# A change to a kernel

A Trainium2 kernel in raw Bass. Each change is traced through the code before it is run; then its result is given, and at the end why.

## The inputs

From the reference program:

~~~python
D_MODEL = 1024
BATCH = 1
SEQ = 512
DEPTH = 1
HGRN_EXPAND = 128
HGRN_WIDTH = D_MODEL
HGRN_HEADS = HGRN_WIDTH // HGRN_EXPAND
HGRN_HEAD_V = HGRN_WIDTH // HGRN_HEADS
HGRN_CHUNK = 16
POOL_WINDOWS = (2, 4, 8, 16)
POOL_GROUPS = len(POOL_WINDOWS)
POOL_WIDTH = D_MODEL
POOL_GROUP_DIM = POOL_WIDTH // POOL_GROUPS
D_FF = 4 * D_MODEL
IN_COLS = 4 * HGRN_WIDTH + POOL_WIDTH + 2 * D_MODEL
DEEPNORM_ALPHA = (2.0 * DEPTH) ** 0.25
DEEPNORM_BETA = (8.0 * DEPTH) ** -0.25
LN_EPS = 1e-5
RMS_EPS = 1e-6
DEPTH_2 = 2
HEAD_DIM = 64
FOX_HEADS = 8
RET_HEADS = 8
FOX_WIDTH = FOX_HEADS * HEAD_DIM
RET_WIDTH = RET_HEADS * HEAD_DIM
EVEN_MIX_WIDTH = FOX_WIDTH + RET_WIDTH
FOX_Q_BLOCK = 128
RET_CHUNK = 128
EVEN_SIZES = (FOX_WIDTH, FOX_WIDTH, FOX_WIDTH, FOX_HEADS, RET_WIDTH, RET_WIDTH, RET_WIDTH, EVEN_MIX_WIDTH)
EVEN_IN = sum(EVEN_SIZES)
EVEN_SPLITS = tuple(int(v) for v in np.cumsum(EVEN_SIZES)[:-1])
NSA_HEADS = 16
NSA_KV_GROUPS = 4
N_BRANCH = 3
CMP_BLOCK = 32
def setup_inputs(seed=0):
    out = dict(first_inputs(seed))
    for name, value in second_inputs(seed + 1).items():
        if name != "x":
            out[name + "_2"] = value
    return out
def setup_inputs(seed=0):
    import zlib
    import numpy as np
    out = dict(_drawn_inputs(seed))
    spreads = {}
    factors = {'lb_logits': 5.079,
     'hgrn_norm_g': 6.294,
     'pool_scale': 3.667,
     'even_b_f_2': 41.875,
     'even_gn_g_2': 2.906,
     'odd_norm_g_2': 3.447,
     'odd_b_gate_2': 7.003,
     'odd_pe_k_2': 8.0,
     'odd_pe_v_2': 3.591}
    for name, (base, spread) in spreads.items():
        noise = np.random.default_rng([zlib.crc32(name.encode()), seed]).standard_normal(out[name].shape)
        drawn = base * np.exp(spread * noise) if base else spread * noise
        out[name] = __import__('jax').numpy.asarray(drawn.astype(out[name].dtype))
    for name, factor in factors.items():
        out[name] = (out[name] * factor).astype(out[name].dtype)
    return out
~~~

## The kernel

This version passes the check below. Parts that the changes do not touch are left out, as marked.

~~~python
from contextlib import ExitStack
import numpy as np
import concourse.bass as bass
from concourse import mybir
F32 = mybir.dt.float32
U32 = mybir.dt.uint32
F16 = mybir.dt.float16
ALU = mybir.AluOpType
ACT = mybir.ActivationFunctionType
AX_X = mybir.AxisListType.X
RMAX = bass.bass_isa.ReduceOp.max
P = 128
SEQ = 512
# ... lines 14 to 16 left out
SLOTW = 256
NSLOT = 3
NHIGH = 2
# ... lines 20 to 22 left out
HEADS_H = 8
CH = 16
D_FF = 4 * DM
HD = 64
# ... lines 27 to 29 left out
LN_EPS = 1e-5
RMS_EPS = 1e-6
GN_EPS = 1e-5
ALPHA = 2.0 ** 0.25
BIG = 1e30
def constants():
# ... lines 36 to 60 left out
    c["eps"] = np.tile(np.array([LN_EPS, RMS_EPS, GN_EPS, 1.0], np.float32), (P, 1))
# ... lines 62 to 75 left out
def build(nc, a, out):
# ... lines 77 to 79 left out
    with ctx:
# ... lines 81 to 90 left out
        scr = sb("scr", [P, 6, SEQ])
# ... lines 92 to 97 left out
        segment = sb("segment", [P, SEQ])
        edge = sb("edge", [P, 4, CH])
        lbl = sb("lbl", [P, 2, 8])
        lbt = sb("lbt", [P, 5, 8])
# ... lines 102 to 107 left out
        eps = sb("eps", [P, 4])
        stat = sb("stat", [P, TT, 20])
        segdec = sb("segdec", [P, 4, 32])
# ... lines 111 to 117 left out
        ps = [ctx.enter_context(nc.psum_tensor(f"bank{i}", [P, SEQ], F32)) for i in range(8)]
        SA, SB = ps[0:4], ps[4:8]
        block = ctx.enter_context(nc.Block())
        stream = []
        def cols(w, c0, n=SLOTW):
            return w[:, c0:c0 + n].rearrange("(k p) n -> p k n", p=P)
        def add(key, w, c0, n, tiles=2):
            for i, c in enumerate(range(0, n, SLOTW)):
                m = min(SLOTW, n - c)
                stream.append((key, cols(w, c0 + c, m), m, tiles * (i + 1)))
        W = a["w_in"][0]
        add("pool", W, 4096, 1024)
        add("gb", W, 6144, 1024)
        stream.append(("wp", a["w_pool"][0].rearrange("g (k p) d -> p (g k) d", p=P), SLOTW, 8))
# ... lines 132 to 139 stand in the diff
            add(f"up{b}", a["w_up"][0], 1024 * b, 1024)
            add(f"dn{b}", a["w_down"][0][1024 * b:1024 * b + 1024, :], 0, 1024, 4)
        W = a["even_w_in_2"][0]
        add("qf", W, 0, 512)
        add("kf", W, 512, 512)
        add("vf", W, 1024, 512, 4)
        add("fl", W, 1536, 8, 1)
        add("qr", W, 1544, 512)
        add("kr", W, 2056, 512)
        add("vr", W, 2568, 512, 4)
        add("ze", W, 3080, 1024)
        add("oe", a["even_w_out_2"][0], 0, 1024, 4)
        W = a["odd_w_in_2"][0]
        add("kc", W, 1024, 256)
        add("vc", W, 1280, 256)
# ... lines 155 to 165 left out
        SPLIT = {"pool", "gb", "f", "q", "v", "og", "ga", "wa", "up0", "up1", "up2", "up3", "qf", "kf", "vf", "fl", "qr",
                 "kr", "vr", "ze", "kc", "vc", "ks", "kw", "vs", "vw", "gl", "qo", "zo"}
        split_slots = [i for i, (key, *_) in enumerate(stream) if key in SPLIT]
        NSPLIT = len(split_slots)
# ... lines 170 to 172 left out
        INPUTS = ("tr0", "gated", "ln1", "rms_e", "rms_o")
        xexp = sb("xexp", [P, 8])
        xsc = sb("xsc", [P, 8])
        xinv = sb("xinv", [P, 8])
        xmax = sb("xmax", [P, 4])
        invq = sb("invq", [P, 12])
        def input_of(i):
            key = stream[i][0]
            if key in ("pool", "gb", "f", "q", "v", "og", "ga"):
# ... lines 182 to 190 stand in the diff
        QSLOTS = {key: at for key, at in (("q", 0), ("qf", 4), ("qo", 6))}
        def undo_q(key, slot):
            c = QSLOTS[key] + slot
            return invq[:, c:c + 1]
        def halves(x):
# ... lines 196 to 200 left out
        x_in = [sem(f"x_in{t}") for t in range(TT)]
        act_chain = sem("act_chain")
        dve_chain = sem("dve_chain")
        S = {}
        mm_done, act_read, dve_read = sem("mm_done"), sem("act_read"), sem("dve_read")
# ... lines 206 to 217 stand in the diff
            (dve_read, "_ev", [("tr0", 8), ("wp", 8), ("q", 8), ("wa", 8), ("o1", 16), ("ln1", 8),
                               *[x for x in mlp if x[0][0] == "d"], ("rms_e", 8), ("qr", 4),
                               ("kr", 4), ("ze", 8), ("oe", 16), ("rms_o", 8), ("gl", 4), ("zo", 8), ("oo", 16)]),
        ):
            n = 0
# ... lines 223 to 225 left out
        def s_(name):
            if name in counted:
                return counted[name][0]
            if name not in S:
                S[name] = sem(name)
            return S[name]
        def n_(name, n):
            return n + (counted[name][1] if name in counted else 0)
        def counter():
            counts = {}
            def own(s):
                counts[s] = counts.get(s, 0) + 1
                return counts[s]
# ... lines 239 to 264 left out
        pooledT, mixT, kT, qT, vslab, gateT = slab
        xhalves = halves(xT[:, :, :])
        ghalves = halves(gateT[:, :, :])
# ... lines 268 to 315 left out
        def _(sp):
# ... lines 317 to 320 left out
            for i, (_, src, n, _) in enumerate(stream):
                if i >= NSLOT:
                    key, _, _, results = stream[i - NSLOT]
                    sp.wait_ge(s_(key + "_mm"), n_(key + "_mm", results))
                sp.dma_start(wring[:, i % NSLOT, :, 0:n], src).then_inc(w_in[i % NSLOT], 16)
        @block.gpsimd
        def _(pool):
            def load_gain(name):
                dst, src = gain[name]
                pool.dma_start(dst, src.to_broadcast([P, DM]).rearrange("p (a n) -> p a n", a=2)).then_inc(s_(name + "_gain"), 16)
            pool.wait_ge(s_("x_max"), 1)
            pool.partition_all_reduce(xexp[:, 0:1], xmax[:, 0:1], P, RMAX).then_inc(s_("x_all"), 1)
            for n in range(NSPLIT):
                if n == 2:
                    pool.wait_ge(s_("x_max"), 2)
                    pool.partition_all_reduce(xexp[:, 1:2], xmax[:, 1:2], P, RMAX).then_inc(s_("x_all"), 1)
                if n == split_index("wa", 1):
                    pool.wait_ge(s_("hg_o"), 8)
                    for t in range(TT):
                        pool.dma_start(res[:, t, :], a["x"][0, t * P:(t + 1) * P, :]).then_inc(s_("x_again"), 16)
                    load_gain("ln1")
                    load_gain("ln1_b")
                if n == split_index("up0", 3):
                    pool.wait_ge(s_("ln1_y"), TT)
                    load_gain("ln2")
                    load_gain("ln2_b")
                    pool.wait_ge(s_("o1_mm"), n_("o1_mm", 16))
                    load_gain("rms_e")
                    pool.dma_start(slab[3][:, :, :], cd["decay"].rearrange("p (l n) -> p l n", l=8)).then_inc(s_("decay_in"), 16)
                    pool.dma_start(sel, cd["sel"].rearrange("p (l n) -> p l n", l=8)).then_inc(s_("decay_in"), 16)
                if n == split_index("kc"):
# ... lines 352 to 375 left out
        def _(pe):
            at = [0]
            def slot(key):
                i = at[0]
                assert stream[i][0] == key, (stream[i][0], key)
                at[0] += 1
                if key in SPLIT:
                    n = split_slots.index(i)
                    pe.wait_ge(s_("w_low"), n + 1)
                    return whigh[:, n % NHIGH, :, :], low_of(i)
                pe.wait_ge(w_in[i % NSLOT], 16 * (i // NSLOT + 1))
                return wring[:, i % NSLOT, :, :]
            def feat_tile(name, w, wcol, src, bank, width=P):
                (wh, wl), (xh, xl) = w, src
                for k in range(KC):
                    pe.matmul(bank, wh[:, k, wcol:wcol + width], xh[:, k, :], start=k == 0, stop=False)
                    pe.matmul(bank, wh[:, k, wcol:wcol + width], xl[:, k, :], start=False, stop=False)
                    mm = pe.matmul(bank, wl[:, k, wcol:wcol + width], xh[:, k, :], start=False, stop=k == KC - 1)
                mm.then_inc(s_(name + "_mm"), 1)
            def feat(name, nm, src, banks):
                for n in range(nm):
                    if n >= 4:
                        pe.wait_ge(s_(name + "_ev"), n_(name + "_ev", n - 3))
                    if n % 2 == 0:
                        w = slot(name)
                    feat_tile(name, w, n % 2 * P, src, banks[n % 4][:, :])
            def tok(name, nslots, src, banks, width=SLOTW):
                for s in range(nslots):
                    w = slot(name)
                    for t in range(TT):
                        n = s * TT + t
                        if n >= 4:
                            pe.wait_ge(s_(name + "_ev"), n_(name + "_ev", n - 3))
                        bank, tt = banks[n % 4][:, 0:width], slice(t * P, (t + 1) * P)
# ... lines 410 to 417 left out
                        mm.then_inc(s_(name + "_mm"), 1)
            def turn(name, src, banks):
                for t in range(TT):
# ... lines 421 to 424 left out
                    for h in range(2):
                        n = 2 * t + h
                        if n >= 4:
                            pe.wait_ge(s_(name + "_ev"), n_(name + "_ev", n - 3))
# ... lines 429 to 431 left out
                        mm.then_inc(s_(name + "_mm"), 1)
            def hgrn_scores(h):
                b = h % 2
                K = [side[:, 9 * b + i, :] for i in range(5)]
                Q = [qT[:, h, :]] + [side[:, 9 * b + 5 + i, :] for i in range(4)]
                for i in range(6):
                    r = 6 * h + i
                    if r >= 4:
                        h0, i0 = divmod(r - 4, 6)
                        if i0 < 3:
                            pe.wait_ge(s_("hg_evd"), 3 * h0 + i0 + 1)
                        else:
                            pe.wait_ge(s_("hg_eva"), 3 * h0 + i0 - 2)
                    bank = SA[r % 4]
                    pe.wait_ge(s_("hg_lv"), 6 * h + min(i + 1, 5) + (i >= 4))
# ... lines 447 to 459 left out
            def hgrn_pv(h):
                pe.wait_ge(s_("hg_evd"), 3 * h + 3)
                pe.wait_ge(s_("hg_eva"), 3 * h + 3)
                if h >= 1:
                    pe.wait_ge(s_("hg_o"), h)
                for j in range(TT):
                    mm = pe.matmul(SB[0][:, j * P:], vtok[:, j, h * P:(h + 1) * P],
                                   prob[:, 4 * (h % 2) + j, j * P:], start=j == 0, stop=j == TT - 1)
                mm.then_inc(s_("hg_pv"), 1)
# ... lines 469 to 473 left out
            def attention(A):
                n, steps, N = A.name, A.steps, len(A.steps)
                for i in range(N + 5):
                    if i < N:
# ... lines 478 to 485 left out
                        bank = ps[i % 3]
# ... lines 487 to 499 left out
                    if i >= 5 and (i - 5) % 4 == 3:
                        s = i - 5
                        u = s // 4
                        h, b, _ = steps[s]
# ... lines 504 to 506 left out
                        if h % 2 == 0 and b == 0:
                            before = h // 2 - (0 if n == "fox" else 1)
# ... lines 509 to 549 left out
            def compress():
                pe.wait_ge(s_("nsa_in"), NSA_IN)
                for x, name in enumerate(("ck", "cv")):
                    banks = (SA, SB)[x]
                    pe.wait_ge(s_(("kc_ev", "vc_ev")[x]), n_(("kc_ev", "vc_ev")[x], 2))
                    for i in range(2):
# ... lines 556 to 564 left out
                        mm.then_inc(s_(name + "_mm"), 1)
# ... lines 566 to 607 left out
            w = slot("wp")
# ... lines 609 to 616 left out
            pe.wait_ge(s_("gb_ev"), n_("gb_ev", 8))
            feat("f", 8, xhalves, SB)
            pe.wait_ge(s_("wp_ev"), n_("wp_ev", 8))
            feat("q", 8, xhalves, SA)
            pe.wait_ge(s_("f_ev"), n_("f_ev", 8))
            tok("v", 4, xhalves, SB)
# ... lines 623 to 643 stand in the diff
            pe.wait_ge(s_("wa_ev"), n_("wa_ev", 8))
            tok("o1", 4, mixT, SA)
            turn("ln1", res, SB)
            for b in range(4):
                if b == 0:
                    pe.wait_ge(s_("ln1_ev"), n_("ln1_ev", 8))
                    pe.wait_ge(s_("o1_ev"), n_("o1_ev", 16))
                else:
                    pe.wait_ge(s_(f"up{b - 1}_ev"), n_(f"up{b - 1}_ev", 8))
                    pe.wait_ge(s_(f"dn{b - 1}_ev"), n_(f"dn{b - 1}_ev", 16))
                feat(f"up{b}", 8, xhalves, SA)
# ... lines 655 to 657 left out
            turn("rms_e", normed, SA)
# ... lines 659 to 716 left out
        def _(act):
            own = counter()
            def ev(name, n, dst, func=ACT.Copy, bank=None, **kw):
                act.wait_ge(s_(name + "_mm"), n_(name + "_mm", n + 1))
                act.activation(dst, bank, func, **kw).then_inc(s_(name + "_ev"), 1)
                act.wait_ge(s_(name + "_ev"), own(s_(name + "_ev")))
            def turned(name, banks):
                c = INPUTS.index(name)
                act.wait_ge(s_("x_scale"), c + 1)
                for n in range(8):
                    t, h = divmod(n, 2)
                    act.wait_ge(s_(name + "_mm"), n_(name + "_mm", n + 1))
                    act.activation(xhalves[0][:, 4 * h:4 * h + 4, t * P:(t + 1) * P],
                                   banks[n % 4][:, :].rearrange("p (j n) -> p j n", j=4), ACT.Copy,
                                   scale=xsc[:, c:c + 1]).then_inc(s_("x_high"), 1)
            def high(i):
                if i < len(stream) and stream[i][0] in SPLIT:
                    n, m = split_slots.index(i), stream[i][2]
                    if n >= NHIGH:
                        key, _, _, results = stream[split_slots[n - NHIGH]]
                        act.wait_ge(s_(key + "_mm"), n_(key + "_mm", results))
                    act.wait_ge(s_("w_scale"), n + 1)
# ... lines 739 to 745 stand in the diff
                e, sc = (0, 1.0) if kind == "ln" else (1, 1.0 / DM)
                act.activation(v, v, ACT.Ln, bias=eps[:, e:e + 1], scale=sc).then_inc(act_chain, 1)
                act.wait_ge(act_chain, own(act_chain))
                act.activation(v, v, ACT.Exp, scale=-0.5).then_inc(s_(name + "_r"), 1)
                act.wait_ge(s_(name + "_r"), own(s_(name + "_r")))
# ... lines 751 to 757 left out
            turned("tr0", SB)
            high(0)
# ... lines 760 to 767 left out
            for i in (1, 2):
                act.activation(lbt[:, i, :], lbt[:, i, :], ACT.Exp).then_inc(s_("lb_e"), 1)
# ... lines 770 to 775 left out
            for m in range(8):
                if m % 2 == 0:
                    period("f", m // 2)
                ev("f", m, kT[:, m, :], ACT.Sigmoid, bank=SB[m % 4][:, :], scale=undo("f", m // 2))
            for m in range(8):
                if m % 2 == 0:
                    period("q", m // 2)
# ... lines 783 to 785 left out
                act.activation(scr[:, m % 2, :], SA[m % 4][:, :], ACT.Sigmoid, scale=undo("q", m // 2)).then_inc(s_("q_sg"), 1)
                act.wait_ge(s_("q_sg"), own(s_("q_sg")))
            for n in range(16):
                s, t = divmod(n, TT)
                if t == 0:
                    period("v", s)
                ev("v", n, vtok[:, t, s * SLOTW:(s + 1) * SLOTW], bank=SB[n % 4][:, 0:SLOTW], scale=undo("v", s))
# ... lines 793 to 808 stand in the diff
                act.wait_ge(s_("hg_lvl"), r + 1)
                act.wait_ge(s_("hg_evd"), 3 * h + 3)
                if h >= 2:
                    act.wait_ge(s_("hg_pv"), h - 1)
                act.activation(diag(prob[0:64, p0:p0 + 4, :].rearrange("p j n -> p (j n)"), 64, 64), SA[r % 4][0:64, :].rearrange("p (j n) -> p j n", j=4)[:, :, 64:P],
                               ACT.Copy).then_inc(s_("hg_eva"), 1)
                act.wait_ge(s_("hg_eva"), own(s_("hg_eva")))
                act.wait_ge(s_("hg_lvl"), r + 2)
                bank = SA[(r + 1) % 4]
                act.activation(prob[:, p0, P:4 * P], bank[:, 0:3 * P], ACT.Copy)
                act.activation(prob[:, p0 + 2, 3 * P:4 * P], bank[:, 3 * P:4 * P], ACT.Copy).then_inc(s_("hg_eva"), 1)
                act.wait_ge(s_("hg_eva"), own(s_("hg_eva")))
                act.wait_ge(s_("hg_lvl"), r + 3)
                act.activation(prob[:, p0 + 1, 2 * P:4 * P], SA[(r + 2) % 4][:, 0:2 * P], ACT.Copy).then_inc(s_("hg_eva"), 1)
                act.wait_ge(s_("hg_eva"), own(s_("hg_eva")))
            def hgrn_square(h):
                act.wait_ge(s_("hg_pv"), h + 1)
                if h >= 2:
# ... lines 827 to 865 stand in the diff
                period("o1", i)
            for t in range(TT):
                rstd("ln1", "ln", t)
            turned("ln1", SB)
            for b in range(4):
                for m in range(8):
                    if m % 2 == 0:
                        period(f"up{b}", m // 2)
                    if m >= 2 or b > 0:
                        act.wait_ge(s_(f"hid{b}" if m >= 2 else f"hid{b - 1}"), n_(f"hid{b}" if m >= 2 else f"hid{b - 1}", m - 1 if m >= 2 else 7 + m))
                    ev(f"up{b}", m, scr[:, m % 2, :], ACT.Relu, bank=SA[m % 4][:, :], scale=undo(f"up{b}", m // 2))
                for i in range(4):
                    period(f"dn{b}", i)
# ... lines 879 to 899 left out
            ins = act.activation(frow[0], SA[0][0:8, :], ACT.Identity, bias=bf_[:, 0:1], scale=undo("fl", 0)[0:8, :])
            ins.then_inc(s_("fl_ev"), 1)
# ... lines 902 to 905 left out
            act.activation(frow[1], frow[1], ACT.Exp, scale=-1.0).then_inc(act_chain, 1)
            act.wait_ge(act_chain, own(act_chain))
            act.activation(frow[1], frow[1], ACT.Ln, bias=eps[0:8, 3:4]).then_inc(s_("fl_ln"), 1)
# ... lines 909 to 918 left out
            for m in range(8):
# ... lines 920 to 924 left out
                act.activation(scr[:, m % 2, :], SA[m % 4][:, :], ACT.Sigmoid, scale=undo("ze", m // 2)).then_inc(s_("ze_sg"), 1)
                act.wait_ge(s_("ze_sg"), own(s_("ze_sg")))
            def attention(A):
                n, steps, N = A.name, A.steps, len(A.steps)
                for i in range(N + 4):
                    if i >= 4:
# ... lines 931 to 936 left out
                        act.activation(pT(u)[:, 0:t + 1, t * P:(t + 1) * P],
                                       TPB[s % 3][:, 0:(t + 1) * P].rearrange("p (j n) -> p j n", n=P), ACT.Copy).then_inc(s_(n + "_te"), 1)
                    if i < N:
                        h, b, t = steps[i]
                        w = (t + 1) * P
                        if n == "fox" and t == 0:
# ... lines 943 to 945 left out
                            act.activation(scr[:, 4 + h % 2, :], OB[1][:, :], ACT.Copy).then_inc(s_("fox_cb"), 1)
                        act.wait_ge(s_(n + "_dm"), i + 1)
                        act.activation(scr[:, i % SCR_S, 0:w], scr[:, i % SCR_S, 0:w], ACT.Exp, scale=-1.0,
                                       bias=tmin[:, i % 8:i % 8 + 1], accum_out=tsum[:, i % 8:i % 8 + 1]).then_inc(s_(n + "_ex"), 1)
            act.wait_ge(s_("ze_ev"), n_("ze_ev", 8))
            attention(FOX)
            def pair(m):
# ... lines 953 to 956 left out
                act.activation(scr[:, 0, :], SB[m % 2][:, :], ACT.Copy).then_inc(s_("rt_oc"), 1)
                act.wait_ge(s_("rt_oc"), own(s_("rt_oc")))
            def pair_stats(m):
# ... lines 960 to 967 left out
                act.activation(scr[:, 3, :], SB[3][:, :], ACT.Ln, bias=eps[:, 2:3]).then_inc(act_chain, 1)
                act.wait_ge(act_chain, own(act_chain))
                act.activation(scr[:, 3, :], scr[:, 3, :], ACT.Exp, scale=-0.5).then_inc(s_("rt_rs"), 1)
# ... lines 971 to 990 left out
            for x, name in enumerate(("kc", "vc")):
                period(name)
                for m in range(2):
                    act.wait_ge(s_(name + "_mm"), n_(name + "_mm", m + 1))
                    bank = (SA, SB)[x][m]
                    for o in range(2):
                        r = slice(o * HD, o * HD + HD)
                        act.activation(a2[x][0:HD, 2 * m + o, :], bank[r, :], ACT.Copy, scale=undo(name, 0)[r, :])
                        ins = act.activation(a2[x][HD:P, 2 * m + o, 0:SEQ - 1], bank[r, 1:SEQ], ACT.Copy, scale=undo(name, 0)[r, :])
                    ins.then_inc(s_(name + "_ev"), 1)
                    act.wait_ge(s_(name + "_ev"), own(s_(name + "_ev")))
            for x in range(2):
# ... lines 1003 to 1006 left out
                for m in range(2):
# ... lines 1008 to 1011 left out
                    act.activation(hsig[:, 128 * c:128 * c + NG * NC], banks[m][:, 0:NG * NC], ACT.Sigmoid,
                                   bias=hbias[:, c:c + 1]).then_inc(s_("hid_sg"), 1)
# ... lines 1014 to 1016 left out
            act.activation(kcmp, SA[2][:, 0:NG * NC], ACT.Copy).then_inc(s_("cmp_ev"), 1)
            act.wait_ge(s_("cmp_ev"), own(s_("cmp_ev")))
            act.wait_ge(s_("cmp_mm"), n_("cmp_mm", 2))
            act.activation(vcmp, SB[2][0:NC, 0:256], ACT.Copy).then_inc(s_("cmp_ev"), 1)
            act.wait_ge(s_("cmp_ev"), own(s_("cmp_ev")))
            for x, name in enumerate(("ks", "kw")):
                period(name)
                for m in range(2):
                    act.wait_ge(s_(name + "_mm"), n_(name + "_mm", m + 1))
                    for o in range(2):
                        r = slice(o * HD, o * HD + HD)
                        act.activation(kdup[x][0:HD, 2 * m + o, :], (SA, SB)[x][m][r, :], ACT.Copy, scale=undo(name, 0)[r, :])
                        ins = act.activation(kdup[x][HD:P, 2 * m + o, :], (SA, SB)[x][m][r, :], ACT.Copy, scale=undo(name, 0)[r, :])
                    ins.then_inc(s_(name + "_ev"), 1)
                    act.wait_ge(s_(name + "_ev"), own(s_(name + "_ev")))
# ... lines 1032 to 1040 left out
            for t in range(TT):
                act.wait_ge(s_("gl_ev"), n_("gl_ev", t + 1))
                act.activation(gates[:, t, :], gates[:, t, :], ACT.Sigmoid).then_inc(s_("gate"), 1)
                act.wait_ge(s_("gate"), own(s_("gate")))
            for m in range(8):
# ... lines 1046 to 1050 left out
                act.activation(scr[:, m % 2, :], SA[m % 4][:, :], ACT.Sigmoid, scale=undo("zo", m // 2)).then_inc(s_("zo_sg"), 1)
                act.wait_ge(s_("zo_sg"), own(s_("zo_sg")))
            for g in range(NG + 1):
                if g < NG:
                    act.wait_ge(s_("cs_d"), g + 1)
                    act.activation(csc[g % 2], csc[g % 2], ACT.Exp, scale=-1.0).then_inc(s_("cs_e"), 1)
                    act.wait_ge(s_("cs_e"), own(s_("cs_e")))
                if g >= 1:
                    for hg in range(4):
                        n = 4 * (g - 1) + hg
                        act.wait_ge(s_("ct_mm"), n + 1)
                        act.activation(pcmp(n), SB[n % 4][0:NC, :], ACT.Copy).then_inc(s_("ct_ev"), 1)
# ... lines 1063 to 1068 left out
        def _(dve):
# ... lines 1070 to 1082 left out
            def input_scale(name):
                c = slice(INPUTS.index(name), INPUTS.index(name) + 1)
                scale_of(xexp[:, c], xsc[:, c], xinv[:, c], None).then_inc(s_("x_scale"), 1)
# ... lines 1086 to 1101 left out
            def measure(i):
                if i < len(stream) and stream[i][0] in SPLIT:
                    key, _, m, _ = stream[i]
                    n = split_slots.index(i)
                    c = slice(n, n + 1)
                    dve.wait_ge(w_in[i % NSLOT], 16 * (i // NSLOT + 1))
                    dve.tensor_reduce(wsc[:, c], wring[:, i % NSLOT, :, 0:m], mybir.AxisListType.XY, ALU.max,
                                      apply_absolute_value=True).then_inc(s_("w_max"), 1)
                    dve.wait_ge(s_("w_all"), n + 1)
                    x = input_of(i)
                    last = scale_of(wexp[:, c], wsc[:, c], winv[:, c], xinv[:, x:x + 1])
                    if key in QSLOTS:
                        q = QSLOTS[key] + i - first_slot(key)
                        last = dve.tensor_scalar(invq[:, q:q + 1], winv[:, c], float(P) ** -0.5 if key == "q" else -HD ** -0.5,
                                                 None, ALU.mult)
                    last.then_inc(s_("w_scale"), 1)
                    dve.wait_ge(s_("w_scale"), own(s_("w_scale")))
            def low(i):
                if i < len(stream) and stream[i][0] in SPLIT:
                    n, m = split_slots.index(i), stream[i][2]
                    dve.wait_ge(s_("w_high"), n + 1)
# ... lines 1123 to 1131 stand in the diff
                    t, h = divmod(n, 2)
                    dve.wait_ge(s_("x_high"), 8 * (i - (i > 0)) + n + 1)
                    dve.scalar_tensor_tensor(xhalves[1][:, 4 * h:4 * h + 4, t * P:(t + 1) * P],
                                             banks[n % 4][:, :].rearrange("p (j n) -> p j n", j=4), xsc[:, i:i + 1],
                                             xhalves[0][:, 4 * h:4 * h + 4, t * P:(t + 1) * P], ALU.mult,
                                             ALU.subtract).then_inc(s_(name + "_ev"), 1)
            def folded(x):
                return x.rearrange("p (a n) -> p a n", a=2)
            def norm(name, kind, dst, banks=None):
                dve.wait_ge(s_(name + "_gain"), 16)
                g = gain[name][0]
                if kind == "ln":
                    dve.wait_ge(s_(name + "_b_gain"), 16)
                    for t in range(TT):
                        st = stat[:, t, 0:12].rearrange("p (a b) -> p a b", a=2)
                        for i in range(2):
                            ins = dve.bn_stats(st[:, i, :], res[:, t, i * 512:(i + 1) * 512])
                        ins.then_inc(dve_chain, 1)
# ... lines 1150 to 1152 left out
                for t in range(TT):
                    dve.wait_ge(s_(name + "_r"), n_(name + "_r", t + 1))
                    if kind == "ln":
# ... lines 1156 to 1160 left out
                        ins = dve.tensor_tensor(folded(res[:, t, :]), folded(res[:, t, :]), gain[name + "_b"][0], ALU.add)
                    else:
                        ins = dve.scalar_tensor_tensor(folded(dst[:, t, :]), folded(res[:, t, :]), stat[:, t, 16:17], g,
                                                       ALU.mult, ALU.mult)
                    ins.then_inc(s_(name + "_y"), 1)
# ... lines 1166 to 1169 left out
            def add_into(name, banks, alpha, done=None):
                for n in range(16):
# ... lines 1172 to 1174 left out
                    dve.wait_ge(s_(name + "_mm"), n_(name + "_mm", n + 1))
                    r = res[:, t, s * SLOTW:(s + 1) * SLOTW]
                    ins = dve.scalar_tensor_tensor(r, r, alpha, banks[n % 4][:, 0:SLOTW], ALU.mult, ALU.add)
                    ins.then_inc(s_(name + "_ev"), 1)
                    if t == TT - 1:
                        after(name, s)
                dve.wait_ge(s_(name + "_ev"), n_(name + "_ev", 16))
                if done:
                    dve.sem_inc(s_(done), TT)
# ... lines 1184 to 1209 left out
            for m in range(8):
# ... lines 1211 to 1216 left out
                for j in range(g + 1):
                    d = 1 << j
                    dst = wpad[j % 2]
                    dve.tensor_tensor(dst[:, CH:], cur[:, CH:], cur[:, CH - d:PADW - d], ALU.add).then_inc(dve_chain, 1)
                    dve.wait_ge(dve_chain, own(dve_chain))
                    cur = dst
                dve.tensor_tensor(cur[:, CH:2 * CH], cur[:, CH:2 * CH], edge[:, g, :], ALU.mult).then_inc(dve_chain, 1)
# ... lines 1224 to 1257 left out
            dve.tensor_tensor(lbt[:, 3, :], l0, mx, ALU.mult).then_inc(dve_chain, 1)
            dve.wait_ge(dve_chain, own(dve_chain))
            dve.tensor_scalar(lbt[:, 4, :], lbt[:, 3, :], -1.0, 1.0, ALU.mult, ALU.add).then_inc(dve_chain, 1)
            dve.wait_ge(dve_chain, own(dve_chain))
            dve.tensor_scalar(lbt[:, 0, :], lbt[:, 4, :], -1.0, None, ALU.mult).then_inc(s_("lb"), 1)
            dve.wait_ge(s_("lb"), own(s_("lb")))
            dve.wait_ge(s_("lb"), 1)
            for i in range(4):
                before("v", i)
                after("v", i)
# ... lines 1268 to 1274 left out
            def hgrn_levels(h):
                b = h % 2
                K = [side[:, 9 * b + i, :] for i in range(5)]
                Q = [qT[:, h, :]] + [side[:, 9 * b + 5 + i, :] for i in range(4)]
                def by(x, n):
# ... lines 1280 to 1310 stand in the diff
                    dve.tensor_copy(mq[:, :, 1], seg[:, :, 0])
# ... lines 1312 to 1318 stand in the diff
                    else:
# ... lines 1320 to 1327 stand in the diff
                    r = 6 * h + i
                    dve.wait_ge(s_("hg_lvl"), r + 1)
                    if h >= 2:
                        dve.wait_ge(s_("hg_pv"), h - 1)
# ... lines 1332 to 1366 stand in the diff
                dve.wait_ge(s_("wa_mm"), n_("wa_mm", m + 1))
                dve.wait_ge(s_("ga_ev"), n_("ga_ev", m + 1))
                dve.scalar_tensor_tensor(kT[:, m, :], SB[m % 4][:, :], undo("wa", m // 2), kT[:, m, :], ALU.mult, ALU.mult).then_inc(dve_chain, 1)
                dve.wait_ge(dve_chain, own(dve_chain))
                dve.tensor_tensor(mixT[:, m, :], mixT[:, m, :], kT[:, m, :], ALU.add).then_inc(s_("wa_ev"), 1)
                dve.wait_ge(s_("wa_ev"), own(s_("wa_ev")))
                if m % 2 == 1:
                    after("wa", m // 2)
            norm_bound("ln1")
            dve.wait_ge(s_("x_again"), 16 * TT)
            add_into("o1", SA, ALPHA)
            norm("ln1", "ln", res, SB)
            for b in range(4):
                for m in range(8):
                    if m % 2 == 0:
                        before(f"up{b}", m // 2)
                    dve.wait_ge(s_(f"up{b}_ev"), n_(f"up{b}_ev", m + 1))
                    if m == 0 and b >= 2:
                        dve.wait_ge(s_(f"dn{b - 2}_mm"), n_(f"dn{b - 2}_mm", 16))
# ... lines 1386 to 1397 left out
            dve.sem_inc(s_("rms_e_x"), TT)
            norm("rms_e", "rms", normed, SA)
            def decayed(name, banks, o):
                for m in range(4):
                    if m % 2 == 0:
                        before(name, m // 2)
                    dve.wait_ge(s_(name + "_mm"), n_(name + "_mm", m + 1))
                    dve.scalar_tensor_tensor(slab[1][:, o + m, :], banks[m][:, :], undo(name, m // 2), slab[3][:, o + m, :],
                                             ALU.mult, ALU.mult).then_inc(s_(name + "_ev"), 1)
# ... lines 1407 to 1426 left out
            def silu(name, dst):
                for m in range(8):
# ... lines 1429 to 1431 left out
                    dve.scalar_tensor_tensor(dst[:, m, :], SA[m % 4][:, :], undo(name, m // 2), scr[:, m % 2, :], ALU.mult,
                                             ALU.mult).then_inc(s_(name + "_ev"), 1)
# ... lines 1434 to 1436 left out
            def attention(A):
                n, steps, N = A.name, A.steps, len(A.steps)
                for i in range(N + 1):
                    if i < N:
# ... lines 1441 to 1446 left out
                        if n == "fox":
                            dve.wait_ge(s_("fox_cb"), h + 1)
                            bias = scr[:, 4 + h % 2, 0:w]
                        else:
                            bias = scr[:, 4 + h % 2, SEQ - w:]
# ... lines 1452 to 1455 left out
                    if i >= 1:
# ... lines 1457 to 1464 left out
                        if n == "fox":
                            ins = dve.tensor_scalar(pr, pr, trec[:, c], None, ALU.mult)
                        else:
                            ins = dve.tensor_scalar(pr, pr, trec[:, c], gates[:, t, 3 * h + 1 + b:3 * h + 2 + b], ALU.mult, ALU.mult)
                        ins.then_inc(s_(n + "_pn"), 1)
# ... lines 1470 to 1592 left out
~~~

## The check

Each version is built for the chip and then run in the instruction-level simulator with its race detector on. The run must end, and the outputs must be finite and agree with the reference within bounds. A version can fail by a data race, a semaphore race, a deadlock, NaN or inf, wrong values, a read of memory that it has not written, or a refusal by the build. The simulator fills memory that was never written with NaN and refuses most reads of bytes that still belong to an earlier tile. The race detector takes semaphore waits and drains, with what follows from them, as order. Queue order serves between TensorE's matmuls and transposes, except in the row-tile case below; on another engine it does not order a compute instruction's write after an earlier compute instruction's read, whatever the distance. It also counts as data races, when nothing orders them, two engines on one PSUM bank and 32-partition quadrant, reads included; two matmuls from different row tiles of one tiling mode into one bank and quadrant; and two Pool instructions in which different Q7 cores both read or both write the same 16 partitions, the cores being counted from each operand's start partition. A wait on an engine's compute instruction covers its earlier compute instructions. Most reads of SBUF or PSUM bytes last written under another tensor's name are refused, padding included.

## Change 1, to the kernel above

~~~diff
--- before.py
+++ after.py
@@ -132,8 +132,9 @@
         add("f", W, 1024, 1024)
         add("q", W, 0, 1024)
         add("v", W, 2048, 1024, 4)
-        add("og", W, 3072, 1024)
-        add("ga", W, 5120, 1024)
+        for i in range(4):
+            for key, c0 in (("og", 3072), ("ga", 5120)):
+                stream.append((key, cols(W, c0 + SLOTW * i, SLOTW), SLOTW, 2 * i + 2))
         add("wa", a["w_a"][0], 0, 1024)
         add("o1", a["w_out"][0], 0, 1024, 4)
         for b in range(4):
@@ -182,9 +183,11 @@
                 return 0
             return 1 if key == "wa" else 2 if key[:2] == "up" else 3 if i < first_slot("kc") else 4
         def first_slot(key):
-            return [k for k, *_ in stream].index(key)
+            return slot_at(key, 0)
+        def slot_at(key, slot):
+            return [i for i, (k, *_) in enumerate(stream) if k == key][slot]
         def split_index(key, slot=0):
-            return split_slots.index(first_slot(key) + slot)
+            return split_slots.index(slot_at(key, slot))
         def undo(key, slot):
             n = split_index(key, slot)
             return winv[:, n:n + 1]
@@ -206,12 +209,11 @@
         mlp = [(f"{x}{b}", n) for b in range(4) for x, n in (("up", 8), ("dn", 16))]
         counted = {}
         for s, kind, stages in (
-            (mm_done, "_mm", [("tr0", 8), ("pool", 8), ("gb", 8), ("wp", 8), ("f", 8), ("q", 8), ("v", 16), ("og", 8),
-                              ("ga", 8), ("wa", 8), ("o1", 16), ("ln1", 8), *mlp, ("rms_e", 8), ("qf", 4), ("kf", 4),
+            (mm_done, "_mm", [("tr0", 8), ("pool", 8), ("gb", 8), ("wp", 8), ("f", 8), ("q", 8), ("v", 16), ("wa", 8), ("o1", 16), ("ln1", 8), *mlp, ("rms_e", 8), ("qf", 4), ("kf", 4),
                               ("vf", 8), ("fl", 1), ("qr", 4), ("kr", 4), ("vr", 8), ("ze", 8), ("oe", 16), ("rms_o", 8),
                               ("kc", 2), ("vc", 2), ("ck", 2), ("cv", 2), ("cmp", 2), ("ks", 2), ("kw", 2), ("vs", 4),
                               ("vw", 4), ("gl", 4), ("qo", 8), ("zo", 8), ("oo", 16)]),
-            (act_read, "_ev", [("pool", 8), ("gb", 8), ("f", 8), ("v", 16), ("og", 8), ("ga", 8),
+            (act_read, "_ev", [("pool", 8), ("gb", 8), ("f", 8), ("v", 16),
                                *[x for x in mlp if x[0][0] == "u"], ("qf", 4), ("kf", 4), ("vf", 8), ("fl", 1),
                                ("vr", 8), ("kc", 2), ("vc", 2), ("cmp", 2), ("ks", 2), ("kw", 2), ("vs", 4),
                                ("vw", 4), ("qo", 8)]),
@@ -623,21 +625,26 @@
             pe.wait_ge(s_("q_ev"), n_("q_ev", 8))
             pe.wait_ge(s_("v_ev"), n_("v_ev", 16))
             for h in range(HEADS_H + 2):
-                if h < HEADS_H:
-                    if h % 2 == 0:
-                        w = slot("og")
-                    if h >= 2:
-                        pe.wait_ge(s_("og_ev"), n_("og_ev", h - 1))
-                    feat_tile("og", w, h % 2 * P, xhalves, SB[2 + h % 2][:, :])
                 if h >= 2:
                     hgrn_ss(h - 2)
+                if h % 2 == 0 and h < HEADS_H:
+                    wo = slot("og")
+                if h % 2 == 1 and h < HEADS_H:
+                    wg = slot("ga")
+                if 1 <= h <= HEADS_H:
+                    if h >= 2:
+                        pe.wait_ge(s_("ga_ev"), h - 1)
+                    feat_tile("ga", wg, (h - 1) % 2 * P, xhalves, SB[3][:, :])
+                if h < HEADS_H:
+                    if h >= 1:
+                        pe.wait_ge(s_("og_ev"), h)
+                    feat_tile("og", wo, h % 2 * P, xhalves, SB[2][:, :])
+                if 1 <= h <= HEADS_H:
+                    hgrn_pv(h - 1)
                 if h < HEADS_H:
                     hgrn_scores(h)
-                if 1 <= h <= HEADS_H:
-                    hgrn_pv(h - 1)
             pe.wait_ge(s_("hg_evd"), 24)
             pe.wait_ge(s_("hg_eva"), 24)
-            feat("ga", 8, xhalves, SA)
             pe.wait_ge(s_("gated"), 8)
             feat("wa", 8, ghalves, SB)
             pe.wait_ge(s_("ga_ev"), n_("ga_ev", 8))
@@ -739,7 +746,7 @@
                     act.activation(whigh[:, n % NHIGH, :, 0:m], wring[:, i % NSLOT, :, 0:m], ACT.Copy,
                                    scale=wsc[:, n:n + 1]).then_inc(s_("w_high"), 1)
             def period(key, slot=0):
-                high(first_slot(key) + slot + 1)
+                high(slot_at(key, slot) + 1)
             def rstd(name, kind, t):
                 act.wait_ge(s_(name + "_v"), n_(name + "_v", t + 1))
                 v = stat[:, t, 16:17]
@@ -793,16 +800,23 @@
             act.wait_ge(s_("q_ev"), n_("q_ev", 8))
             act.wait_ge(s_("lb"), 1)
             def hgrn_gates(h):
-                if h >= 1:
-                    act.wait_ge(s_("hg_k1"), h)
-                act.activation(scr[:, 0, :], kT[:, h, :], ACT.Ln, bias=lbt[:, 3, h:h + 1],
-                               scale=lbt[:, 4, h:h + 1]).then_inc(s_("hg_lf"), 1)
-                act.wait_ge(s_("hg_lf"), own(s_("hg_lf")))
-                act.wait_ge(s_("hg_G"), h + 1)
-                act.activation(scr[:, 2, :], scr[:, 1, :], ACT.Exp).then_inc(s_("hg_e"), 1)
-                act.wait_ge(s_("hg_e"), own(s_("hg_e")))
-                act.activation(scr[:, 0, :], scr[:, 1, :], ACT.Exp, scale=-1.0).then_inc(s_("hg_e"), 1)
-                act.wait_ge(s_("hg_e"), own(s_("hg_e")))
+                if h < HEADS_H:
+                    if h >= 1:
+                        act.wait_ge(s_("hg_k1"), h)
+                    act.activation(scr[:, 0, :], kT[:, h, :], ACT.Ln, bias=lbt[:, 3, h:h + 1],
+                                   scale=lbt[:, 4, h:h + 1]).then_inc(s_("hg_lf"), 1)
+                if h >= 2:
+                    act.wait_ge(s_("hg_ss"), h - 1)
+                    if h >= 3:
+                        act.wait_ge(s_("hg_o"), h - 2)
+                    act.activation(scr[:, 5, :], SB[1][:, :], ACT.Ln, bias=eps[:, 1:2], scale=1.0 / P).then_inc(s_("hg_ln"), 1)
+                if h < HEADS_H:
+                    act.wait_ge(s_("hg_G"), h + 1)
+                    act.activation(scr[:, 2, :], scr[:, 1, :], ACT.Exp).then_inc(s_("hg_e"), 1)
+                    act.activation(scr[:, 0, :], scr[:, 1, :], ACT.Exp, scale=-1.0).then_inc(s_("hg_e"), 1)
+                if h >= 2:
+                    act.wait_ge(s_("hg_ln"), h - 1)
+                    act.activation(scr[:, 5, :], scr[:, 5, :], ACT.Exp, scale=-0.5).then_inc(s_("hg_rs"), 1)
             def hgrn_copies(h):
                 p0 = 4 * (h % 2)
                 r = 6 * h + 3
@@ -827,39 +841,20 @@
                     act.wait_ge(s_("hg_ss"), h - 1)
                 act.activation(scr[:, 3 + h % 2, :], SB[0][:, :], ACT.Square).then_inc(s_("hg_sq"), 1)
                 act.wait_ge(s_("hg_sq"), own(s_("hg_sq")))
-            def hgrn_rms(h):
-                act.wait_ge(s_("hg_ss"), h + 1)
-                if h >= 1:
-                    act.wait_ge(s_("hg_o"), h)
-                ins = act.activation(scr[:, 5, :], SB[1][:, :], ACT.Ln, bias=eps[:, 1:2], scale=1.0 / P)
-                ins.then_inc(s_("hg_ln"), 1)
-                act.wait_ge(s_("hg_ln"), own(s_("hg_ln")))
-                act.wait_ge(s_("hg_ln"), h + 1)
-                act.activation(scr[:, 5, :], scr[:, 5, :], ACT.Exp, scale=-0.5).then_inc(s_("hg_rs"), 1)
-                act.wait_ge(s_("hg_rs"), own(s_("hg_rs")))
+            first_og = first_slot("og")
             for h in range(HEADS_H + 2):
-                if h < HEADS_H and h % 2 == 0:
-                    period("og", h // 2)
-                if h < HEADS_H:
-                    hgrn_gates(h)
-                if h >= 2:
-                    hgrn_rms(h - 2)
+                hgrn_gates(h)
                 if 1 <= h <= HEADS_H:
                     hgrn_copies(h - 1)
+                    ev("ga", h - 1, kT[:, h - 1, :], ACT.Sigmoid, bank=SB[3][:, :], scale=undo("ga", (h - 1) // 2))
                 if h < HEADS_H:
-                    ev("og", h, gateT[:, h, :], bank=SB[2 + h % 2][:, :], scale=undo("og", h // 2))
-                if h >= 1 and h <= HEADS_H:
+                    ev("og", h, gateT[:, h, :], ACT.Sigmoid, bank=SB[2][:, :], scale=undo("og", h // 2))
+                    high(first_og + h + 1)
+                if h >= 2:
+                    act.wait_ge(s_("gate_x"), h - 1)
+                    act.activation(ghalves[0][:, h - 2, :], qT[:, h - 2, :], ACT.Copy, scale=xsc[:, 1:2]).then_inc(s_("gate_high"), 1)
+                if 1 <= h <= HEADS_H:
                     hgrn_square(h - 1)
-            for h in range(HEADS_H):
-                act.activation(gateT[:, h, :], gateT[:, h, :], ACT.Sigmoid).then_inc(s_("og_sg"), 1)
-                act.wait_ge(s_("og_sg"), own(s_("og_sg")))
-            for h in range(HEADS_H):
-                act.wait_ge(s_("gate_x"), h + 1)
-                act.activation(ghalves[0][:, h, :], qT[:, h, :], ACT.Copy, scale=xsc[:, 1:2]).then_inc(s_("gate_high"), 1)
-            for m in range(8):
-                if m % 2 == 0:
-                    period("ga", m // 2)
-                ev("ga", m, kT[:, m, :], ACT.Sigmoid, bank=SA[m % 4][:, :], scale=undo("ga", m // 2))
             for i in range(4):
                 period("wa", i)
             for i in range(4):
@@ -1123,9 +1118,9 @@
                     dve.scalar_tensor_tensor(low_of(i)[:, :, 0:m], wring[:, i % NSLOT, :, 0:m], wsc[:, n:n + 1],
                                              whigh[:, n % NHIGH, :, 0:m], ALU.mult, ALU.subtract).then_inc(s_("w_low"), 1)
             def before(key, slot=0):
-                low(first_slot(key) + slot + 1)
+                low(slot_at(key, slot) + 1)
             def after(key, slot=0):
-                measure(first_slot(key) + slot + 2)
+                measure(slot_at(key, slot) + 2)
             def turned_low(name, banks, ns):
                 i = INPUTS.index(name)
                 for n in ns:
@@ -1280,31 +1275,8 @@
                     return x.rearrange("p (s w) -> p s w", s=n)
                 def wide(x, n, w):
                     return x.unsqueeze(2).to_broadcast([P, n, w])
-                dve.wait_ge(s_("hg_lf"), n_("hg_lf", h + 1))
-                if h >= 1:
-                    dve.wait_ge(s_("hg_e"), 2 * h)
-                dve.tensor_tensor_scan(scr[:, 1, :], segment[:, :], scr[:, 0, :], 0.0, ALU.mult, ALU.add).then_inc(s_("hg_G"), 1)
-                dve.wait_ge(s_("hg_G"), own(s_("hg_G")))
-                dve.tensor_scalar(kT[:, h, :], kT[:, h, :], lbt[:, 0, h:h + 1], lbt[:, 4, h:h + 1], ALU.mult, ALU.add).then_inc(dve_chain, 1)
-                dve.wait_ge(dve_chain, own(dve_chain))
-                dve.wait_ge(s_("hg_e"), 2 * h + 2)
-                dve.tensor_copy(segdec[:, 0, :], by(scr[:, 2, :], 32)[:, :, CH - 1]).then_inc(dve_chain, 1)
-                dve.wait_ge(dve_chain, own(dve_chain))
-                dve.tensor_tensor(Q[0], Q[0], scr[:, 2, :], ALU.mult).then_inc(dve_chain, 1)
-                dve.wait_ge(dve_chain, own(dve_chain))
-                ins = dve.tensor_tensor(kT[:, h, :], kT[:, h, :], scr[:, 0, :], ALU.mult)
-                ins.then_inc(s_("hg_lv"), 1)
-                dve.wait_ge(s_("hg_lv"), own(s_("hg_lv")))
-                dve.wait_ge(s_("hg_lv"), 6 * h + 1)
-                dve.sem_inc(s_("hg_k1"), 1)
-                if h >= 2:
-                    dve.wait_ge(s_("hg_lvl"), 6 * (h - 1))
-                dve.tensor_tensor(by(K[0], 32), by(kT[:, h, :], 32), wide(segdec[:, 0, :], 32, CH), ALU.mult)\
-                    .then_inc(s_("hg_lv"), 1)
-                dve.wait_ge(s_("hg_lv"), own(s_("hg_lv")))
-                dve.wait_ge(s_("hg_lv"), 6 * h + 2)
-                for l in range(4):
-                    n, w = 32 >> l, CH << l
+                def joins(l):
+                    n = 32 >> l
                     seg = segdec[:, l, 0:n].rearrange("p (i o) -> p i o", o=2)
                     mq = mulq[:, l, 0:n].rearrange("p (i o) -> p i o", o=2)
                     mk = mulk[:, l, 0:n].rearrange("p (i o) -> p i o", o=2)
@@ -1312,7 +1284,27 @@
                     if l < 3:
                         dve.tensor_tensor(segdec[:, l + 1, 0:n // 2], seg[:, :, 0], seg[:, :, 1], ALU.mult)
                     dve.tensor_copy(mk[:, :, 0], seg[:, :, 1]).then_inc(dve_chain, 1)
-                    dve.wait_ge(dve_chain, own(dve_chain))
+                dve.wait_ge(s_("hg_e"), 2 * h + 2)
+                dve.tensor_copy(segdec[:, 0, :], by(scr[:, 2, :], 32)[:, :, CH - 1]).then_inc(dve_chain, 1)
+                segdec_there = own(dve_chain)
+                dve.tensor_tensor(Q[0], Q[0], scr[:, 2, :], ALU.mult)
+                dve.tensor_tensor(kT[:, h, :], kT[:, h, :], scr[:, 0, :], ALU.mult).then_inc(s_("hg_lv"), 1)
+                dve.wait_ge(dve_chain, segdec_there)
+                joins(0)
+                joined = own(dve_chain)
+                dve.wait_ge(s_("hg_lv"), 6 * h + 1)
+                dve.sem_inc(s_("hg_k1"), 1)
+                if h >= 2:
+                    dve.wait_ge(s_("hg_lvl"), 6 * (h - 1))
+                dve.tensor_tensor(by(K[0], 32), by(kT[:, h, :], 32), wide(segdec[:, 0, :], 32, CH), ALU.mult)\
+                    .then_inc(s_("hg_lv"), 1)
+                for l in range(4):
+                    n, w = 32 >> l, CH << l
+                    dve.wait_ge(dve_chain, joined)
+                    if l < 3:
+                        joins(l + 1)
+                        joined = own(dve_chain)
+                    dve.wait_ge(s_("hg_lv"), 6 * h + 2 + l)
                     if l < 3:
                         dve.tensor_tensor(by(Q[l + 1], n), by(Q[l], n), wide(mulq[:, l, 0:n], n, w), ALU.mult)
                         ins = dve.tensor_tensor(by(K[l + 1], n), by(K[l], n), wide(mulk[:, l, 0:n], n, w), ALU.mult)
@@ -1320,8 +1312,13 @@
                         dve.tensor_tensor(by(Q[4], 4)[:, 2:4, :], by(Q[3], 4)[:, 2:4, :], wide(mulq[:, 3, 2:4], 2, w), ALU.mult)
                         ins = dve.tensor_tensor(by(K[4], 4)[:, 0:2, :], by(K[3], 4)[:, 0:2, :], wide(mulk[:, 3, 0:2], 2, w), ALU.mult)
                     ins.then_inc(s_("hg_lv"), 1)
-                    dve.wait_ge(s_("hg_lv"), own(s_("hg_lv")))
-                    dve.wait_ge(s_("hg_lv"), 6 * h + 3 + l)
+            def hgrn_cumulate(h):
+                dve.wait_ge(s_("hg_lf"), h + 1)
+                if h >= 1:
+                    dve.wait_ge(s_("hg_e"), 2 * h)
+                dve.tensor_tensor_scan(scr[:, 1, :], segment[:, :], scr[:, 0, :], 0.0, ALU.mult, ALU.add).then_inc(s_("hg_G"), 1)
+                dve.tensor_scalar(kT[:, h, :], kT[:, h, :], lbt[:, 0, h:h + 1], lbt[:, 4, h:h + 1], ALU.mult, ALU.add).then_inc(dve_chain, 1)
+                dve.wait_ge(dve_chain, own(dve_chain))
             def hgrn_masks(h):
                 p0 = 4 * (h % 2)
                 for i in range(3):
@@ -1332,35 +1329,35 @@
                     dve.copy_predicated(diag(prob[:, p0:p0 + 4, :].rearrange("p j n -> p (j n)"), 0, P),
                                         levels[:, i, :].unsqueeze(1).to_broadcast([P, 4, P]),
                                         SA[r % 4][:, :].rearrange("p (j n) -> p j n", j=4)).then_inc(s_("hg_evd"), 1)
-                    dve.wait_ge(s_("hg_evd"), own(s_("hg_evd")))
                     dve.wait_ge(s_("hg_evd"), r - 3 * h + 1)
             def hgrn_out(h):
                 dve.wait_ge(s_("hg_rs"), h + 1)
                 dve.scalar_tensor_tensor(qT[:, h, :], SB[0][:, :], ng[:, h:h + 1], scr[:, 5, :], ALU.mult, ALU.mult)\
                     .then_inc(s_("hg_o"), 1)
-                dve.wait_ge(s_("hg_o"), own(s_("hg_o")))
-            for h in range(HEADS_H + 2):
-                if 1 <= h <= HEADS_H:
-                    hgrn_masks(h - 1)
-                if h < HEADS_H and h % 2 == 0:
-                    before("og", h // 2)
-                if h < HEADS_H:
-                    hgrn_levels(h)
-                if h < HEADS_H and h % 2 == 1:
-                    after("og", h // 2)
-                if h >= 2:
-                    hgrn_out(h - 2)
-            for h in range(HEADS_H):
-                dve.wait_ge(s_("og_sg"), h + 1)
+                dve.wait_ge(s_("og_ev"), h + 1)
                 dve.wait_ge(s_("hg_o"), h + 1)
                 dve.tensor_tensor(qT[:, h, :], gateT[:, h, :], qT[:, h, :], ALU.mult).then_inc(s_("gate_x"), 1)
-            for h in range(HEADS_H):
+            def gate_low(h):
                 dve.wait_ge(s_("gate_high"), h + 1)
                 dve.scalar_tensor_tensor(ghalves[1][:, h, :], qT[:, h, :], xsc[:, 1:2], ghalves[0][:, h, :], ALU.mult,
                                          ALU.subtract).then_inc(s_("gated"), 1)
-            for i in range(4):
-                before("ga", i)
-                after("ga", i)
+            first_og = first_slot("og")
+            for h in range(HEADS_H + 2):
+                if 1 <= h <= HEADS_H:
+                    measure(first_og + h + 1)
+                if h < HEADS_H:
+                    hgrn_cumulate(h)
+                if 1 <= h <= HEADS_H:
+                    hgrn_masks(h - 1)
+                if h >= 2:
+                    hgrn_out(h - 2)
+                if h < HEADS_H:
+                    hgrn_levels(h)
+                if h >= 3:
+                    gate_low(h - 3)
+                if h < HEADS_H:
+                    low(first_og + h + 1)
+            gate_low(HEADS_H - 1)
             for m in range(8):
                 if m % 2 == 0:
                     before("wa", m // 2)
~~~

### Trace

1. The hunks, in order.
- Stream: og and ga slots alternate, og0, ga0, og1, ga1, ..., ga3, with results `2 * i + 2`.
- `slot_at` added; `split_index`, `period`, `before`, `after` use it.
- `og` and `ga` leave `counted`, so `og_mm`, `ga_mm`, `og_ev`, `ga_ev` become their own semaphores.
- PE: ga joins the head loop on SB[3], og now uses SB[2] alone, `hgrn_pv` goes before `hgrn_scores`.
- ACT: `hgrn_gates` absorbs the rms part; several own waits go; ga sigmoid goes to `kT[:, h-1]`; og is sigmoided at evacuation; `gate_high` is in the loop; `high(first_og + h + 1)`.
- DVE: `joins`, `hgrn_cumulate`, fewer waits in levels, gate product in `hgrn_out`, `gate_low`, and `measure(first_og + h + 1)` at the head of iterations 1 to 8, `low(first_og + h + 1)` at the end of 0 to 7.

2. Stream indices. With F = first_og: og0 F, ga0 F+1, og1 F+2, ga1 F+3, og2 F+4, ga2 F+5, og3 F+6, ga3 F+7, wa0 F+8, wa1 F+9. PE calls `slot("og")` at h=0,2,4,6 and `slot("ga")` at 1,3,5,7, so the assert `stream[i][0] == key` holds. At h=2, og1 is taken while `wg` still holds ga0 for ga(1). They sit in opposite `n % NHIGH` positions, and ga1 in ga0's position waits `ga_mm` 2, which ga(1) gives. Closed.

3. Uncounted semaphores. PE waits `ga_ev` h-1: at h=2 it needs 1, at h=8 it needs 7, each from the evacuation of the tile before. `n_("ga_ev", 8)` is now plain 8. DVE's `n_("ga_ev", m + 1)` is m+1. The list loses og and ga on mm and ev alike, so bases agree. Closed.

4. `high`. `period("v", 3)` gives F. In the loop h=0 gives F+1 (waits v3), h=1 gives F+2 (waits `og_mm` 2, from og(1) in PE iteration 1), h=2 gives F+3 (waits `ga_mm` 2, from ga(1) in PE iteration 2), h=7 gives wa0 (waits `og_mm` 8, from og(7)). Then `period("wa", 0)` gives wa1. None is missed or doubled. DVE `low` covers F+1 to F+8 and `before("wa", 0)` continues with F+9. Closed.

5. kT overwritten by ga. `ev("ga", h - 1, kT[:, h - 1, :], ...)` runs after `hgrn_copies(h - 1)`, whose last `hg_lvl` wait is for 6(h-1)+6. All six score groups of that head are finished, and PE had waited `hg_lv` 6(h-1)+6, which covers DVE's reads of kT. Closed.

6. scr and dropped own waits. Is scr[0] overwritten early? Ln at h waits `hg_k1` h, and `sem_inc` on `hg_k1` follows `dve.wait_ge(s_("hg_lv"), 6 * h + 1)`, covering the reads of scr[0] and scr[2]; DVE itself had waited `hg_e` 2h+2. The second Exp writes scr[0] after `hg_G`, behind the scan that read it. The scan at h waits `hg_e` 2h before writing scr[1]. scr[5]: Ln waits `hg_o` h-2, the previous reader. Ordered.

7. `joins`. joins(0) waits `segdec_there`; joins(l+1) follows `dve.wait_ge(dve_chain, joined)`, so segdec[l+1] is complete. K and Q at level l+1 wait `hg_lv` 6h+2+l. The next head's writes to mulq and mulk follow the chain wait in `hgrn_cumulate`, which covers the earlier reads. Closed.

8. PSUM. wa starts on SB after `gated` 8; that follows `gate_high` 8, which ACT issues after waiting for `ga_ev` 8. So SB[0..3] are drained. SA is freed by `hg_evd` 24 and `hg_eva` 24. Closed.

9. `gate_low(0)` runs at DVE h=3, before og(4) to og(7) reach gateT. Does `ghalves[1][:, 0, :]` overlap a later head's gateT? `halves` is in lines left out, so the question stays open. If each head's halves share that head's bytes, it is sound; no verdict rests on it.

10. Progress of PE, ACT and DVE for a middle trip, h=4. DVE `measure(F+5)` needs the DMA of ga2, which needs slot F+2 (og1) consumed: `og_mm` 4, from og(3) in PE iteration 3, before scores(3). Cumulate(4) needs Ln(4), and ACT iteration 3 ends with square(2), fed by pv(2), which PE now issues before scores(3). Masks(3) then free scores(3) at i=4. No cycle among these three engines.

11. The Pool engine. `measure(i)` contains `dve.wait_ge(s_("w_all"), n + 1)`, supplied by Pool's loop over n. That loop has
`if n == split_index("wa", 1): pool.wait_ge(s_("hg_o"), 8)`,
ahead of the rest of trip n. Which `measure` is the one for wa1? At DVE h=8 the call is `measure(first_og + 9)`, and step 2 gives F+9 = wa1. Before the change, wa1 was measured by `after("ga", 3)`, after all heads had produced `hg_o`.

12. `hg_o` when DVE reaches h=8. `hgrn_out(h - 2)` runs at h=2..9, after `measure` in iterations 2 to 8. Iterations 2 to 7 gave heads 0 to 5, so `hg_o` is 6. Heads 6 and 7 come later in iterations 8 and 9, behind the blocked wait. DVE waits for `w_all` = n+1; Pool waits for `hg_o` = 8; only DVE increments `hg_o` in the printed code.

13. Could Pool supply that count without passing the wait? The lines doing the reduction for w (within 352 to 375) are left out. The printed trip begins with these `if` blocks, and the only reductions printed before the wait increment `x_all`. One reduction per trip gives n increments from trips 0 to n-1, while DVE needs n+1. Trip n is therefore required, and it is behind `hg_o` 8. The cycle does not depend on timing.

14. The rest of the machine then stops. PE in iteration 7 holds in scores(7) at i=4 for `hg_evd` 22, from masks(7) in DVE iteration 8. ACT in iteration 8 gets no `hg_ss` past what PE finished. Nothing outside can raise `hg_o`.

15. Weighing. The removed waits, the ga/kT reuse and the banks close. The layout of `halves` is an unseen possibility only. The Pool wait on `hg_o` 8 against DVE's early measurement of wa1 is certain on every schedule. The forecast is a deadlock at head-loop iteration 8.

Verdict before the run: it deadlocks (chance of passing: 4 in 100).

### Result

The version deadlocked.

~~~text
DeadlockException: Deadlock detected!
simulate(): machine quiescent with 10 timeline(s) still parked — deadlock:
  Core 0: DVE waits for PL, PL waits for DVE.
  Core 0: DVE is stuck at I-11699 (TensorScalarPtr, kernel.py:1067): w_all (Sem119) is 29 and must be >= 30. PL I-352 (PartitionAllReduce, kernel.py:366) would add 1, but comes 6 instructions after I-345, where PL is stuck; 50 more instructions would add to it.
  Core 0: PL is stuck at I-345 (DMACopy, kernel.py:342): hg_o (Sem120) is 6 and must be >= 8. DVE I-11721 (TensorScalarPtr, kernel.py:1335) would add 1, but comes 12 instructions after I-11699, where DVE is stuck; 1 more instruction would add to it.
  Core 0: ACT is stuck at I-8810 (EventSemaphore, just before kernel.py:812): hg_ss (Sem145) is 6 and must be >= 7. PE I-2462 (Matmult, kernel.py:475) would add 1, but comes 7 instructions after I-2453, where PE is stuck; 1 more instruction would add to it.
  Core 0: PE is stuck at I-2453 (EventSemaphore, just before kernel.py:455): hg_evd (Sem140) is 21 and must be >= 22. DVE I-11710 (CopyPredicated, kernel.py:1329) would add 1, but comes 6 instructions after I-11699, where DVE is stuck; 2 more instructions would add to it.
  Core 0: SP is stuck
~~~

## Trying a fix

Steps 11 to 13 found it. `split_index("wa", 1)` is 29, so DVE at `measure(first_og + h + 1)` with h = 8 asks `w_all` for 30. Pool trip 29 waits first for `hg_o` 8, which stands at 6. Moving Pool's block to the trip of wa2 keeps the early measurement.

~~~diff
--- before.py
+++ after.py
@@ -337,5 +337,5 @@
                     pool.wait_ge(s_("x_max"), 2)
                     pool.partition_all_reduce(xexp[:, 1:2], xmax[:, 1:2], P, RMAX).then_inc(s_("x_all"), 1)
-                if n == split_index("wa", 1):
+                if n == split_index("wa", 2):
                     pool.wait_ge(s_("hg_o"), 8)
                     for t in range(TT):
~~~

Trip 29 no longer waits for `hg_o`, so DVE passes iteration 8 and finishes `hgrn_out(6)` and `hgrn_out(7)`. The wa2 reduction is asked for by `after("wa", 0)`, after all heads. The reload of `res` keeps its guard and still precedes the waits for `x_again` and the ln1 gains. What remains is a race or wrong value that the deadlock hid, above all the unseen layout of `halves` under `gate_low`; that is the main doubt. Chance of passing: 82 in 100.

The patched version passed the check.

The pass confirms that trip 29 can serve DVE inside the head loop and that no second fault showed; the patched version was not run on a chip. It cures the cycle: the load of `res` keeps its `hg_o` guard. It gives up the earlier place of that load and of the ln1 gains, now one trip later. Another way, not run, is to move DVE's `measure` of wa1 behind `hgrn_out(7)`, which runs at h=9; behind the `hgrn_out` of h=8 it would still find `hg_o` at 7.

## Why change 1 failed

A server that works its trips in order must not wait, before a trip's increment, for something that the requester produces only after receiving it. The Pool line also stands in the kernel before the change. There `after("ga", 3)` measured wa1 after the head loop, when DVE had already issued all eight `hg_o` increments. By the code's semaphores, a chip would hang too (not run).

The trace in hindsight. The forecast was right, by the right cause; steps 11 to 13 decided it. Step 14's `hg_evd` 22 in scores(7) at i=4 is also printed.

Step 13 rested on left-out lines for the place of the w reduction; the message confirms it, since I-352 comes after I-345. Step 9 left the layout of `halves` open. The patched version keeps `gate_low` where it was and raises nothing in the simulator, which settles that doubt for the check only.

To carry over. When a change makes one engine request a service earlier (here `measure` of wa1 inside the head loop), check every wait that the serving engine meets before that trip's increment, and whether the requester produces what it waits for only later.
